# A change to a kernel

A Trainium2 kernel in raw Bass. Each change is traced through the code before it is run; then its result is given, and at the end why.

## The inputs

From the reference program:

~~~python
D_MODEL = 1024
BATCH = 1
SEQ = 256
DEPTH = 2
N_A_LAYERS = DEPTH // 2
N_B_LAYERS = DEPTH - N_A_LAYERS
N_DENSE = (DEPTH + 1) // 2
N_MOE = DEPTH // 2
CONV_K = 31
N_HEADS = 16
HEAD_DIM = D_MODEL // N_HEADS
MOBA_BLOCK = 256
MOBA_TOPK = 3
Q_CHUNK = 32
D_FF = ((8 * D_MODEL // 3 + 255) // 256) * 256
N_EXPERTS = 8
TOP_K_EXPERTS = 2
D_FF_EXPERT = 7 * D_MODEL // 2
ALPHA = (2.0 * DEPTH) ** 0.25
BETA = (8.0 * DEPTH) ** -0.25
LN_EPS = 1e-5
NEG_INF = -1e30
ADA_INIT = 0.5
DEPTH_2 = 1
CHUNK = 64
N_PREV_CHUNKS = 8
BAND = (N_PREV_CHUNKS + 1) * CHUNK
HEAD_DIM_2 = 64
N_HEADS_ATTN = 8
N_HEADS_RWKV = 8
D_ATTN = N_HEADS_ATTN * HEAD_DIM_2
D_RWKV = N_HEADS_RWKV * HEAD_DIM_2
REL_CLIP = 128
DECAY_LORA = 64
AAA_LORA = 64
MV_LORA = 32
GATE_LORA = 160
N_GROUPS = 4
EXPERTS_PER_GROUP = 8
N_EXPERTS_2 = N_GROUPS * EXPERTS_PER_GROUP
TOP_K_IN_GROUP = 2
D_EXPERT = 256
D_PLE = 256
DEEPNORM_ALPHA = (2 * DEPTH_2) ** 0.25
DEEPNORM_BETA = (8 * DEPTH_2) ** -0.25
Q0 = 0
def setup_inputs(seed=0):
    out = dict(first_inputs(seed))
    for name, value in second_inputs(seed + 1).items():
        if name != "x":
            out[name + "_2"] = value
    return out
def setup_inputs(seed=0):
    import zlib
    import numpy as np
    out = dict(_drawn_inputs(seed))
    spreads = {}
    factors = {'ada_b': 3.056,
     'conv_in_b': 4.486,
     'conv_dw_b': 4.397,
     'conv_norm_b': 5.362,
     'conv_out_b': 3.159,
     'kv_ada_b': 4.901,
     'router_b': 2.863,
     'rel_bias_2': 36.92,
     'decay_up_2': 7.658,
     'aaa_base_2': 6.919,
     'k_k_2': 54.183,
     'k_a_2': 8.0,
     'r_k_2': 3.43,
     'gn_g_2': 29.677,
     'gn_b_2': 38.956,
     'router_grp_bias_2': 8.0,
     'router_exp_bias_2': 21.713,
     'w_branch_attn_2': 2.682}
    for name, (base, spread) in spreads.items():
        noise = np.random.default_rng([zlib.crc32(name.encode()), seed]).standard_normal(out[name].shape)
        drawn = base * np.exp(spread * noise) if base else spread * noise
        out[name] = jnp.asarray(drawn.astype(out[name].dtype))
    for name, factor in factors.items():
        out[name] = (out[name] * factor).astype(out[name].dtype)
    return out
~~~

## The kernel

This version passes the check below. Parts that the changes do not touch are left out, as marked.

~~~python
import math
from contextlib import ExitStack
import concourse.bass as bass
from concourse import mybir
F32 = mybir.dt.float32
F32R = mybir.dt.float32r
I32 = mybir.dt.int32
ALU = mybir.AluOpType
ACT = mybir.ActivationFunctionType
AX = mybir.AxisListType.X
P = 128
UNIT = 2048
PE_BLOCKS = 3
SLOTS = 128
RAW, SPLIT = 6, 3
# ... lines 16 to 36 left out
        self.t, self.eng, self.name = tally, eng, name
        self.stage = "start"
        self.last = None
    def tick(self, label=None):
        name = f"{self.name} {self.stage}"
        self.t.count[name] = self.t.count.get(name, 0) + 1
        self.last = (name, self.t.count[name])
        if label:
            self.t.mark(label, *self.last)
        return self.t.sem(name)
    def own(self):
        return self.t.sem(self.last[0]), self.last[1]
# ... lines 49 to 71 left out
def block_pair(nc, A, out, known):
    D, S = 1024, A["x"].shape[1]
# ... lines 74 to 87 left out
    def add(key, w, c0, cols=256, kt=KT, split=True, r0=0):
# ... lines 89 to 181 left out
    with ExitStack() as ctx:
# ... lines 183 to 206 left out
        ident = sb("ident", [P, P])
# ... lines 208 to 221 left out
        before = sb("before", [P, P])
# ... lines 223 to 239 left out
        m_iu = sb("m_iu", [P, P])[:, :]
# ... lines 241 to 263 left out
        def take(pe, job, group="A"):
            i = T.rot.get(group, 0)
            T.rot[group] = i + 1
            b = GROUPS[group][i % len(GROUPS[group])]
            if T.occupant.get(b):
                pe.eng.wait_ge(*T.at("ev " + T.occupant[b]))
            T.occupant[b] = job
            T.banks[job] = b
            return bank[b]
# ... lines 273 to 296 left out
        m_su, m_sl16, m_d16 = (alibi[:, P * i:P * i + P] for i in range(3))
        m_o32, m_o64, m_d64 = prF[:, 1024:1152], prTF[:, 1024:1152], uF[:, 2048:2176]
        four = lambda t: t.rearrange("p (i n) -> p i n", i=4)
        bc4 = lambda m: m.unsqueeze(1).to_broadcast([P, 4, P])
        rt_, kt_, bt_, at_ = tA[:, 0:4, :], tA[:, 4:8, :], tC[:, 4:8, :], tD[:, 0:4, :]
# ... lines 302 to 305 left out
        XA = by_h(flat(tB)[:, 0:1024]), XA2[:, :, :]
        ArbT = by_h(uF[:, 0:1024]), ArbT2[:, :, :]
        ArkT = by_h(uF[:, 1024:2048]), ArkT2[:, :, :]
        ZV = ZV1, ZV2[:, :]
        rF = flat(relb)
        mS = (prF[:, 0:512], prTF[:, 0:512]), (rF[:, 0:512], rF[:, 512:1024])
        mAt = prF[:, 512:1024], rF[:, 1024:1536]
        mSt = prTF[:, 512:1024], rF[:, 1536:2048]
# ... lines 314 to 361 left out
        def attention(pe, name, heads, Q, K, V, between=None):
            mm = nc.tensor.matmul
            bank_o = {}
            for i in range(heads + 3):
                if i < heads:
                    h = i
                    b = take(pe, f"{name} s {h}")
                    k, r = h // 2, slice(64 * (h % 2), 64 * (h % 2) + 64)
                    pe.eng.wait_ge(*T.at(f"{name} qT {k // 2}"))
                    pe.eng.wait_ge(*T.at(f"{name} kT {k // 2}"))
                    mm(b[:, 0:P], Q[r, k, 0:P], K[r, k, 0:P], start=True, stop=True)
                    mm(b[:, P:3 * P], Q[r, k, P:S], K[r, k, :], start=True, stop=True).then_inc(pe.tick(f"mm {name} s {h}"), 1)
                if between:
                    between(i)
                if 2 <= i < heads + 2:
                    h = i - 2
                    b = take(pe, f"{name} pT {h}", "B")
                    pe.eng.wait_ge(*T.at(f"{name} p {h}"))
                    for c in range(3):
                        last = nc.tensor.transpose(b[:, c * P:(c + 1) * P], pr[:, h % 3, c * P:(c + 1) * P],
                                                   ident[:, :])
                    last.then_inc(pe.tick(f"mm {name} pT {h}"), 1)
                if i >= 3:
                    h = i - 3
                    k, r = h // 2, slice(64 * (h % 2), 64 * (h % 2) + 64)
                    if h % 2 == 0:
                        bank_o[k] = take(pe, f"{name} o {k}", "C")
                    b = bank_o[k]
                    pe.eng.wait_ge(*T.at(f"{name} pT {h}"))
                    pe.eng.wait_ge(*T.at(f"{name} v"))
                    hs = slice(64 * h, 64 * h + 64)
                    mm(b[r, 0:S], V[:, 0, hs], prT[:, h % 3, 0:2 * P], start=True, stop=False,
                       skip_group_check=True)
                    mm(b[r, P:S], V[:, 1, hs], prT[:, h % 3, 2 * P:3 * P], start=False, stop=True,
                               skip_group_check=True).then_inc(pe.tick(f"mm {name} o {h}"), 1)
        def rwkv_pe(pe):
            mm = nc.tensor.matmul
            pe.stage = "rwkv"
            def job(name, body, waits=(), group="A"):
                b = take(pe, name, group)
                for label in waits:
                    pe.eng.wait_ge(*T.at(label))
                body(b).then_inc(pe.tick("mm " + name), 1)
            def each(n, one):
                def body(b):
                    for i in range(n):
                        last = one(b, i)
                    return last
                return body
            pe.eng.wait_ge(*T.at("lora landed"))
            for j in range(2):
                blk = lambda w, i: w[:, (2 * j + i) * P:(2 * j + i + 1) * P]
                job(f"zw {j}", each(2, lambda b, i: mm(b[:, i * S:(i + 1) * S], blk(du[0:64, :], i),
                                                           tB[0:64, 7, :], start=True, stop=True)), ["tanh w"])
                job(f"za {j}", each(2, lambda b, i: mm(b[:, i * S:(i + 1) * S], blk(du[64:P, :], i),
                                                           tB[64:P, 4, :], start=True, stop=True)), ["mix 7"])
                def gate(b, i):
                    mm(b[:, i * S:(i + 1) * S], blk(gu1, i), tB[:, 5, :], start=True, stop=False)
                    return mm(b[:, i * S:(i + 1) * S], blk(gu2, i), tB[:, 6, :], start=False, stop=True)
                job(f"gg {j}", each(2, gate), ["sigmoid g"])
            pe.eng.wait_ge(*T.at("chunk masks"))
            for a in range(TT):
                job(f"vtok {a}", each(4, lambda b, i: nc.tensor.transpose(
                    b[:, i * P:(i + 1) * P], tB[:, i, a * P:(a + 1) * P], ident[:, :])), ["mix 7"])
            for name, tile, w in (("ss", lambda k: tC[:, k, :], "k squared"), ("rk", lambda k: tC[:, k, :], "r k")):
                for j in range(2):
                    job(f"{name} {j}", each(2, lambda b, i: mm(b[:, i * S:(i + 1) * S], m_d64,
                                                                   tile(2 * j + i), start=True, stop=True)), [w])
            pe.eng.wait_ge(*T.at("decayed"))
            f4 = lambda t: (lambda i: t[:, i * P:(i + 1) * P])
            def prod(l, rr):
                return each(4, lambda b, i: mm(b[:, i * P:(i + 1) * P], l(i), rr(i), start=True, stop=True))
            def tok(a):
                cs = slice(a * P, (a + 1) * P)
# ... lines 436 to 449 stand in the diff
                job(f"S2 {n} 0", prod(f4(mSt[q]), f4(mS[q][0])), group=f"q{q}")
                job(f"S2t {n} 0", prod(f4(mS[q][0]), f4(mSt[q])), group=f"q{q}")
            def zv(a, q):
                n = f"{a} {q}"
                pe.eng.wait_ge(*T.at(f"Mak {n}"))
                pe.eng.wait_ge(*T.at("Vtok"))
# ... lines 456 to 464 stand in the diff
                power = mS[q][(lev + 1) % 2]
                if lev < 2:
                    job(f"S2 {n} {lev + 1}", prod(f4(mSt[q]), f4(power)), group=f"q{q}")
                if lev < 1:
                    job(f"S2t {n} {lev + 1}", prod(f4(power), f4(mSt[q])), group=f"q{q}")
                pe.eng.wait_ge(*T.at(f"TX {n} {lev}"))
                job(f"XS {n} {lev}", prod(f4(power), lambda i: XA[a][:, 2 * i + q, :]), group=f"q{q}")
            def turn_x(a, q, o):
                n = f"{a} {q}"
                pe.eng.wait_ge(*T.at(f"TX {n} {3 + o}"))
                job(f"TR {n} {o}", each(4, lambda b, i: nc.tensor.transpose(
                    b[:, i * P:(i + 1) * P], XA[a][:, 2 * i + q, :], ident[:, :])), group=f"q{q}")
            def joined(a, q, o):
                n = f"{a} {q}"
                pe.eng.wait_ge(*T.at(f"off {n} {o}"))
                pe.eng.wait_ge(*T.at(f"ev TR {n} {o}"))
                job(f"Q {n} {o}", prod(f4(mSt[q]), f4(mT[q])), group=f"q{q}")
            def joined_x(a, q, o):
                n = f"{a} {q}"
                pe.eng.wait_ge(*T.at(f"ev Q {n} {o}"))
                job(f"XQ {n} {o}", prod(f4(mS[q][0]), lambda i: XA[a][:, 2 * i + q, :]), group=f"q{q}")
            by_chunk = lambda c: (slice(64 * (c % 2), 64 * (c % 2) + 64), slice(64 * c, 64 * c + 64))
            of_head = lambda h: (slice(64 * (h % 2), 64 * (h % 2) + 64), h // 2, slice(64 * h, 64 * h + 64))
            def state_p(c):
                b0, t64 = by_chunk(c)
                pe.eng.wait_ge(*T.at(f"S {c}"))
                b = [take(pe, f"P {c} {q}", f"q{q}") for q in range(2)]
                for h in range(HEADS2):
                    r, i, _ = of_head(h)
                    last = mm(b[h % 2][b0, 64 * i:64 * i + 64], at_[r, i, t64], Sc[r, i, :], start=True, stop=True)
                    if h >= HEADS2 - 2:
                        last.then_inc(pe.tick(f"mm P {c} {h % 2}"), 1)
            def state_u(c):
                b0, _ = by_chunk(c)
                a = c // 2
                if c % 2 == 0:
                    for q in range(2):
                        pe.eng.wait_ge(*T.at(f"TX {a} {q} 5"))
                        pe.eng.wait_ge(*T.at(f"ev ZV {a} {q}"))
                if c:
                    pe.eng.wait_ge(*T.at(f"P {c}"))
                src = Pm if c else ZV[0]
                job(f"U {c}", each(8, lambda b, h: mm(b[b0, 64 * h:64 * h + 64], XA[a][b0, h, b0],
                                                      src[b0, 64 * h:64 * h + 64], start=True, stop=True)), group="state")
            def state_s(c):
                b0, _ = by_chunk(c)
                a = c // 2
                pe.eng.wait_ge(*T.at(f"U {c}"))
                pe.eng.wait_ge(*T.at(f"tok {a}"))
                def body(b, h):
                    r, i, hs = of_head(h)
                    o = b[r, 64 * i:64 * i + 64]
                    mm(o, ktok[b0, hs], Vtok[b0, a, hs], start=True, stop=False, skip_group_check=True)
                    return mm(o, btok[b0, hs], U[b0, hs], start=False, stop=True, skip_group_check=True)
                job(f"S {c}", each(8, body), group="state")
            def out_block(a, h):
                return ps_y[a][64 * (h % 2):64 * (h % 2) + 64, (h // 2) * P:(h // 2 + 1) * P]
            ps_y = {}
            def y_v(a):
                ps_y[a] = take(pe, f"ys {a}", "y")
                for q in range(2):
                    pe.eng.wait_ge(*T.at(f"Ark {a} {q}"))
                for h in range(HEADS2):
                    mm(out_block(a, h), Vtok[:, a, 64 * h:64 * h + 64], ArkT[a][:, h, :], start=h < 2, stop=False,
                       skip_group_check=True)
            def y_s(c):
                _, t64 = by_chunk(c)
                a = c // 2
                pe.eng.wait_ge(*T.at(f"S {c}"))
                for h in range(HEADS2):
                    r, i, _ = of_head(h)
                    o = ps_y[a][r, i * P + 64 * (c % 2):i * P + 64 * (c % 2) + 64]
                    mm(o, Sc[r, i, :], rt_[r, i, t64], start=False, stop=False,
                       skip_group_check=True).then_inc(pe.tick(f"mm ys {c}"), 1)
            def y_u(a):
                for q in range(2):
                    pe.eng.wait_ge(*T.at(f"Arb {a} {q}"))
                pe.eng.wait_ge(*T.at(f"U {2 * a + 1}"))
                for h in range(HEADS2):
                    last = mm(out_block(a, h), U[:, 64 * h:64 * h + 64], ArbT[a][:, h, :], start=False, stop=True,
# ... lines 545 to 558 stand in the diff
            for o in range(2):
# ... lines 560 to 576 stand in the diff
            level(1, 0, 1)
            state_s(1)
            level(1, 1, 1)
            level(1, 0, 2)
            level(1, 1, 2)
            y_v(0)
            y_s(1)
            turn_x(1, 0, 0)
            turn_x(1, 1, 0)
            y_u(0)
            joined(1, 0, 0)
            joined(1, 1, 0)
            tok(1)
            joined_x(1, 0, 0)
            joined_x(1, 1, 0)
            state_p(2)
            turn_x(1, 0, 1)
            turn_x(1, 1, 1)
            y_v(1)
            joined(1, 0, 1)
            joined(1, 1, 1)
            y_s(2)
            joined_x(1, 0, 1)
            joined_x(1, 1, 1)
            state_u(2)
            state_s(2)
            state_p(3)
            y_s(3)
            state_u(3)
            y_u(1)
            for name, tile, w in (("gm", lambda k: yT[:, k, :], "y 1"), ("gv", lambda k: GhF[:, k, :], "y squared")):
                for j in range(2):
                    job(f"{name} {j}", each(2, lambda b, i: mm(b[:, i * S:(i + 1) * S], m_d64,
                                                                   tile(2 * j + i), start=True, stop=True)), [w])
        def rwkv_act(act):
            run = nc.scalar.activation
            act.stage = "rwkv"
            act.eng.wait_ge(*T.at("mix 7"))
            run(tB[0:64, 7, :], tB[0:64, 4, :], ACT.Tanh).then_inc(act.tick("tanh w"), 1)
            run(tB[:, 5:7, :], tB[:, 5:7, :], ACT.Sigmoid).then_inc(act.tick("sigmoid g"), 1)
            for j in range(2):
                act.eng.wait_ge(*T.at(f"mm zw {j}"))
                for i in range(2):
                    run(tC[:, 2 * j + i, :], ps(f"zw {j}")[:, i * S:(i + 1) * S], ACT.Sigmoid,
                                 bias=col("decay_base_2", 2 * j + i)).then_inc(act.tick(f"ev zw {j}"), 1)
                act.eng.wait_ge(*T.at(f"mm za {j}"))
                for i in range(2):
                    run(tC[:, 4 + 2 * j + i, :], ps(f"za {j}")[:, i * S:(i + 1) * S], ACT.Sigmoid,
                                 bias=col("aaa_base_2", 2 * j + i)).then_inc(act.tick(f"ev za {j}"), 1)
                act.eng.wait_ge(*T.at(f"mm gg {j}"))
                run(gg[:, 2 * j:2 * j + 2, :], ps(f"gg {j}")[:, :].rearrange("p (k t) -> p k t", k=2),
                             ACT.Copy).then_inc(act.tick(f"ev gg {j}"), 1)
            T.mark("w a g", *act.last)
            for a in range(TT):
                act.eng.wait_ge(*T.at(f"mm vtok {a}"))
                run(Vtok[:, a, :], ps(f"vtok {a}")[:, :], ACT.Copy).then_inc(act.tick(f"ev vtok {a}"), 1)
            T.mark("Vtok", *act.last)
            act.eng.wait_ge(*T.at("k k_k"))
            act.eng.wait_ge(*T.at("ld done"))
            run(tC[:, 0:4, :], tD[:, 0:4, :], ACT.Square).then_inc(act.tick("k squared"), 1)
            act.eng.wait_ge(*T.at("norm2"))
            run(tC[:, 0:4, :], tC[:, 0:4, :], ACT.Sqrt).then_inc(act.tick("norm"), 1)
            act.eng.wait_ge(*T.at("L done"))
            act.eng.wait_ge(*T.at("mm wa 1.1"))
            run(GhF[:, 0:4, :], four(uF[:, 0:1024]), ACT.Exp).then_inc(act.tick(), 1)
            run(GhF[:, 4:8, :], four(uF[:, 0:1024]), ACT.Exp, scale=-1.0).then_inc(act.tick(), 1)
            run(four(uF[:, 1024:2048]), four(uF[:, 1024:2048]), ACT.Exp).then_inc(act.tick(), 1)
# ... lines 644 to 647 left out
            def tok(a):
                for name, dst in (("ktok", ktok), ("btok", btok)):
# ... lines 650 to 652 left out
                    run(dst, ps(f"{name} {a}")[:, :], ACT.Copy).then_inc(act.tick(f"ev {name} {a}"), 1)
                T.mark(f"tok {a}", *act.last)
            def zv(a, q):
                n = f"{a} {q}"
                act.eng.wait_ge(*T.at(f"mm ZV {n}"))
                dst = ZV[a].rearrange("p (i q v) -> p i q v", i=4, q=2)[:, :, q, :]
                run(dst, ps(f"ZV {n}")[:, 0:256].rearrange("p (i v) -> p i v", i=4), ACT.Copy)\
                    .then_inc(act.tick(f"ev ZV {n}"), 1)
            def square(a, q, lev):
                n = f"{a} {q}"
                act.eng.wait_ge(*T.at(f"mm S2 {n} {lev}"))
                run(mS[q][(lev + 1) % 2], ps(f"S2 {n} {lev}")[:, :], ACT.Copy)\
                    .then_inc(act.tick(f"ev S2 {n} {lev}"), 1)
                if lev < 2:
                    act.eng.wait_ge(*T.at(f"mm S2t {n} {lev}"))
                    run(mSt[q], ps(f"S2t {n} {lev}")[:, :], ACT.Copy).then_inc(act.tick(f"ev S2t {n} {lev}"), 1)
# ... lines 669 to 673 left out
            def joined(a, q, o):
                n = f"{a} {q}"
                act.eng.wait_ge(*T.at(f"mm Q {n} {o}"))
                run(mS[q][0], ps(f"Q {n} {o}")[:, :], ACT.Copy).then_inc(act.tick(f"ev Q {n} {o}"), 1)
            def state_u(c):
                b0 = slice(64 * (c % 2), 64 * (c % 2) + 64)
# ... lines 680 to 684 left out
            def y_out(a):
                act.eng.wait_ge(*T.at(f"mm yu {a}"))
                run(yT[:, :, a * P:(a + 1) * P], four(ps(f"ys {a}")[:, :]), ACT.Copy).then_inc(act.tick(f"ev ys {a}"), 1)
# ... lines 688 to 717 left out
                             ACT.Sqrt, scale=1.0 / 64, bias=eps[:, 1:2]).then_inc(act.tick(f"ev gv {j}"), 1)
            T.mark("y std", *act.last)
            act.eng.wait_ge(*T.at("y out"))
            run(Gh[:, 0:4, :], yT, ACT.Copy).then_inc(act.tick("Gh wb"), 1)
        def rwkv_dve(dve):
            tt, ts, stt = nc.vector.tensor_tensor, nc.vector.tensor_scalar, nc.vector.scalar_tensor_tensor
            dve.stage = "rwkv"
            dve.eng.wait_ge(*T.at("w a g"))
            dve.eng.wait_ge(*T.at("routing constants"))
            for j in range(2):
                s = slice(2 * j, 2 * j + 2)
                ts(tC[:, s, :], tC[:, s, :], -math.exp(-0.5), None, ALU.mult).then_inc(dve.tick(), 1)
            dve.eng.wait_ge(*T.at("mix 7"))
            for k in range(4):
                ts(tD[:, k, :], tA[:, 4 + k, :], col("k_k_2", k), None, ALU.mult).then_inc(dve.tick(), 1)
            T.mark("k k_k", *dve.last)
            dve.eng.wait_ge(*dve.own())
            for k in range(4):
                for c in range(4):
                    cs = slice(64 * c, 64 * c + 64)
                    nc.vector.tensor_tensor_scan(uF[:, 256 * k + 64 * c:256 * k + 64 * c + 64],
                                                          ones[:, 0:64], tC[:, k, cs], 0.0, ALU.mult, ALU.add).then_inc(dve.tick(), 1)
            dve.eng.wait_ge(*dve.own())
            tt(four(uF[:, 1024:2048]), four(uF[:, 0:1024]), tC[:, 0:4, :], ALU.subtract).then_inc(dve.tick("L done"), 1)
            T.mark("ld done", *dve.last)
            for j in range(2):
                dve.eng.wait_ge(*T.at(f"mm ss {j}"))
                ts(tC[:, 2 * j:2 * j + 2, :], ps(f"ss {j}")[:, :].rearrange("p (k t) -> p k t", k=2),
                            1e-24, None, ALU.max).then_inc(dve.tick(f"ev ss {j}"), 1)
            T.mark("norm2", *dve.last)
            dve.eng.wait_ge(*T.at("norm"))
            nc.vector.reciprocal(tC[:, 0:4, :], tC[:, 0:4, :]).then_inc(dve.tick(), 1)
            dve.eng.wait_ge(*dve.own())
            tt(tD[:, 0:4, :], tD[:, 0:4, :], tC[:, 0:4, :], ALU.mult).then_inc(dve.tick(), 1)
            dve.eng.wait_ge(*dve.own())
            for k in range(4):
                ts(tC[:, k, :], tC[:, 4 + k, :], 1.0, col("k_a_2", k), ALU.subtract, ALU.mult).then_inc(dve.tick(), 1)
            dve.eng.wait_ge(*dve.own())
            tt(tC[:, 4:8, :], tC[:, 4:8, :], tD[:, 0:4, :], ALU.mult).then_inc(dve.tick(), 1)
            dve.eng.wait_ge(*dve.own())
            for k in range(4):
                stt(tA[:, 4 + k, :], tC[:, k, :], 1.0, tA[:, 4 + k, :], ALU.add, ALU.mult).then_inc(dve.tick(), 1)
            dve.eng.wait_ge(*dve.own())
            for k in range(4):
                stt(tC[:, k, :], tA[:, 4 + k, :], col("r_k_2", k), tA[:, k, :], ALU.mult, ALU.mult).then_inc(dve.tick(), 1)
            T.mark("r k", *dve.last)
            dve.eng.wait_ge(*dve.own())
            dve.eng.wait_ge(*T.at("exps"))
            tt(rt_, rt_, GhF[:, 0:4, :], ALU.mult).then_inc(dve.tick(), 1)
            tt(kt_, kt_, GhF[:, 4:8, :], ALU.mult).then_inc(dve.tick(), 1)
            tt(bt_, bt_, GhF[:, 4:8, :], ALU.mult).then_inc(dve.tick(), 1)
            stt(at_.rearrange("p k t -> p (k t)"), at_.rearrange("p k t -> p (k t)"), -1.0,
                         uF[:, 1024:2048], ALU.mult, ALU.mult).then_inc(dve.tick(), 1)
            T.mark("decayed", *dve.last)
            for j in range(2):
                s = slice(2 * j, 2 * j + 2)
                dve.eng.wait_ge(*T.at(f"mm rk {j}"))
                dve.eng.wait_ge(*T.at("mm rk 1"))
                tt(tC[:, s, :], tB[:, s, :], ps(f"rk {j}")[:, :].rearrange("p (k t) -> p k t", k=2),
                            ALU.mult).then_inc(dve.tick(f"ev rk {j}"), 1)
            nc.vector.memset(Sc, 0.0).then_inc(dve.tick("S 0"), 1)
            dve.eng.wait_ge(*T.at("chunk masks"))
            dve.eng.wait_ge(*T.at("ev vtok 1"))
            by_head = lambda t, q: t.rearrange("p (i q) t -> p i q t", q=2)[:, :, q, :]
            def masked(a, q, job, dst, mask):
                n = f"{job} {a} {q}"
# ... lines 784 to 800 stand in the diff
                tt(x, x, four(ps(job)[:, :]), ALU.add).then_inc(dve.tick("ev " + job), 1)
                T.mark(f"TX {a} {q} {mark}", *dve.last)
            def off(a, q, o):
                tt(four(mSt[q]), four(mAt[q]), bc4((m_o32, m_o64)[o]), ALU.mult).then_inc(dve.tick(f"off {a} {q} {o}"), 1)
            def state_p(c):
                b0 = slice(64 * (c % 2), 64 * (c % 2) + 64)
                for q in range(2):
                    dve.eng.wait_ge(*T.at(f"mm P {c} {q}"))
                    dve.eng.wait_ge(*T.at(f"ev ZV {c // 2} {q}"))
                    part = lambda t: t.rearrange("p (i q v) -> p i q v", i=4, q=2)[b0, :, q, :]
                    tt(part(Pm), four(ps(f"P {c} {q}")[b0, 0:256]), part(ZV[c // 2]), ALU.add)                        .then_inc(dve.tick(f"ev P {c} {q}"), 1)
                T.mark(f"P {c}", *dve.last)
            def state_s(c):
                dve.eng.wait_ge(*T.at(f"mm S {c}"))
                if c:
                    dve.eng.wait_ge(*T.at(f"mm ys {c}"))
                tt(Sc, Sc, four(ps(f"S {c}")[:, 0:256]), ALU.add).then_inc(dve.tick(f"ev S {c}"), 1)
                dve.eng.wait_ge(*dve.own())
# ... lines 819 to 832 stand in the diff
                for q in range(2):
                    add(a, q, f"XS {a} {q} 2", 3)
                    off(a, q, 0)
                if a:
                    state_s(1)
                for o in range(2):
                    for q in range(2):
                        add(a, q, f"XQ {a} {q} {o}", 4 + o)
                        if o == 0:
                            off(a, q, 1)
                    if a and o == 0:
                        state_p(2)
            state_s(2)
            state_p(3)
            for j in range(2):
                o = yT[:, 2 * j:2 * j + 2, :].rearrange("p k t -> p (k t)")
                dve.eng.wait_ge(*T.at(f"mm gm {j}"))
                dve.eng.wait_ge(*T.at("mm gm 1"))
                stt(o, ps(f"gm {j}")[:, :], -1.0 / 64, o, ALU.mult, ALU.add).then_inc(dve.tick(f"ev gm {j}"), 1)
            T.mark("y centred", *dve.last)
            dve.eng.wait_ge(*T.at("y std"))
            nc.vector.reciprocal(GhF[:, 4:8, :], GhF[:, 4:8, :]).then_inc(dve.tick(), 1)
            dve.eng.wait_ge(*dve.own())
            tt(yT, yT, GhF[:, 4:8, :], ALU.mult).then_inc(dve.tick(), 1)
            dve.eng.wait_ge(*dve.own())
            for k in range(4):
                ts(yT[:, k, :], yT[:, k, :], col("gn_g_2", k), col("gn_b_2", k), ALU.mult, ALU.add).then_inc(dve.tick(), 1)
            dve.eng.wait_ge(*dve.own())
            tt(yT, yT, bonus, ALU.add).then_inc(dve.tick(), 1)
            dve.eng.wait_ge(*dve.own())
            tt(yT, yT, gg, ALU.mult).then_inc(dve.tick("y out"), 1)
            dve.eng.wait_ge(*T.at("Gh wb"))
            tt(Gh[:, 4:8, :], yT, Gh[:, 0:4, :].bitcast(F32), ALU.subtract).then_inc(dve.tick("Gl wb"), 1)
        def bank_view(b):
            return b[:, :].rearrange("p (a c) -> p a c", a=TT)
        gather_order = []
        for k in range(KT):
            gather_order.append((0, "hi", k))
            if k >= 3:
                gather_order.append((0, "lo", k - 3))
        gather_order += [(0, "lo", k) for k in range(KT - 3, KT)]
        gather_order += [(1, part, k) for k in range(KT) for part in ("hi", "lo")]
        gather_bank = lambda i: (i + 4) % 8
        gate_bank, value_bank = (lambda n: n % 2), (lambda n: 2 + n % 2)
        TURN, DOWN, SPARE = 4, 5, 7
        turn_bank = [DOWN, DOWN + 1, SPARE, SPARE]
        def tok_parts(m, j):
            s = (split_before[m.first] + 2) % SPLIT
            both = [ring[:, s, :].rearrange("p (a d) -> p a d", a=TT) for ring in (ring_hi, ring_lo)]
            b = bank_view(ps(f"{m.name} tok {j}"))
            if m.G == 1:
                return [t[:, :, 256 * j:256 * j + 256] for t in both] + [b]
            h, q = 512 * (j // 2), slice(64 * (j % 2), 64 * (j % 2) + 64)
            return [t[:, :, h:h + 512].rearrange("p a (k q) -> p a q k", k=4)[:, :, q, :] for t in both] + \
                [b.rearrange("p a (q k) -> p a q k", k=4)]
        def moe_end_banks(m):
            p = 1 - (m.N - 1) % 2
            return [gate_bank(p), value_bank(p), SPARE, gate_bank(1 - p)]
        def moe_pe(pe, m, H):
            mm, eng, nm = nc.tensor.matmul, pe.eng, m.name
            U, SB = m.first, split_before[m.first]
            tok = [ring[:, (SB + 2) % SPLIT, :].rearrange("p (a d) -> p a d", a=TT) for ring in (ring_hi, ring_lo)]
            n_log = m.E + (m.groups if m.groups > 1 else 0)
            b = take(pe, nm + " logits")
            pe.eng.wait_ge(*T.at(f"{nm} router landed"))
            for a in range(TT):
# ... lines 899 to 903 left out
            for j in range(4):
                b = take(pe, f"{nm} tok {j}")
                for a in range(TT):
                    for k in range(2):
                        last = nc.tensor.transpose(b[:, (2 * a + k) * P:(2 * a + k + 1) * P],
                                                   H[:, 2 * j + k, a * P:(a + 1) * P], ident[:, :])
                last.then_inc(pe.tick(f"mm {nm} tok {j}"), 1)
            b = take(pe, nm + " count", "B")
# ... lines 912 to 963 left out
            def turn(n):
# ... lines 965 to 967 left out
                for k in range(4):
                    last = nc.tensor.transpose(bank[TURN][:, k * P:(k + 1) * P], hid[n % 2][:, k * P:(k + 1) * P],
                                               ident[:, :])
                last.then_inc(pe.tick(f"mm {nm} turn {n}"), 1)
            def down(n):
# ... lines 973 to 979 left out
                for h in range(2):
                    i = m.unit(n, 4 + h)
                    wh, wl = (w.rearrange("p (k n) -> p k n", n=D) for w in halves(i))
                    for c in range(2):
                        o, ns = bank[DOWN + c][:, :], slice(512 * c, 512 * c + 512)
# ... lines 985 to 1001 left out
            def turn_sel(q):
# ... lines 1003 to 1006 left out
                for i in range(2):
                    for a in range(TT):
                        last = nc.tensor.transpose(bank[turn_bank[q]][:, i * S + a * P:i * S + a * P + P],
                                                   psel[:, a, (2 * q + i) * P:(2 * q + i + 1) * P].bitcast(F32),
                                                   ident[:, :])
# ... lines 1012 to 1054 left out
        def moe_act(act, m):
# ... lines 1056 to 1086 left out
            for j in range(4):
                act.eng.wait_ge(*T.at(f"mm {nm} tok {j}"))
                dst, _, src = tok_parts(m, j)
                run(dst, src, ACT.Copy).then_inc(act.tick(f"{nm} tok_hi {j}"), 1)
# ... lines 1091 to 1136 left out
        def moe_dve(dve, m):
# ... lines 1138 to 1161 left out
            def rank(src, n, k, dst):
# ... lines 1163 to 1174 left out
                nc.vector.tensor_reduce(dst, w1.rearrange("p g e j -> p (g e) j"), AX, ALU.add).then_inc(dve.tick(), 1)
# ... lines 1176 to 1222 left out
            for hf in range(2):
                cs = slice(512 * hf, 512 * hf + 512)
                for a in range(TT):
                    ts(psel[:, a, cs], slots[:, cs], rmax[:, a, 7:8], None, ALU.is_equal).then_inc(dve.tick(), 1)
                dve.eng.wait_ge(*dve.own())
                for a in range(TT):
                    stt(psel[:, a, cs], slots[:, cs], rmax[:, a, 0:1], psel[:, a, cs].bitcast(F32),
                        ALU.is_equal, ALU.add).then_inc(dve.tick(), 1)
                T.mark(f"{nm} psel {hf}", *dve.last)
            for j in range(4):
                dve.eng.wait_ge(*T.at(f"{nm} tok_hi {j}"))
                hi_, dst, src = tok_parts(m, j)
                tt(dst, src, hi_.bitcast(F32), ALU.subtract).then_inc(dve.tick(f"ev {nm} tok {j}"), 1)
# ... lines 1236 to 1280 left out
            def hidden(n):
# ... lines 1282 to 1287 left out
                for e in range(512 // w):
                    cs = slice(e * w, (e + 1) * w)
                    i = 0 if m.G == 1 else 2 * (n % 2) + e
                    stt(hid[n % 2][:, cs], gate_act[n % 2][:, cs], ge[:, g, i:i + 1], src[:, cs],
# ... lines 1292 to 1340 left out
        def rest_sp(sp, m, w_gate, w_up, w_down):
            eng, R = sp.eng, lambda what: T.sem(f"{m.name}_rest_{what}")
            per, total = rest_chunks(eng, m)
            with when_full(sp, m):
                with eng.Fori(0, m.E) as e:
                    with eng.Fori(0, per) as c:
                        n = e * per + c
                        eng.wait_ge(R("dve"), n * 7 + 1)
                        for h in range(2):
                            eng.dma_start(rest_w[:, 4 * h:4 * h + 4, :], w_gate(e, slice(512 * h, 512 * h + 512), c))\
                               .then_inc(R("load"), 16)
                        eng.wait_ge(R("pe"), n * 4 + 2)
                        for h in range(2):
                            eng.dma_start(rest_w[:, 4 * h:4 * h + 4, :], w_up(e, slice(512 * h, 512 * h + 512), c))\
# ... lines 1355 to 1358 left out
        def rest_pe(pe, m, H):
            mm, eng, R = nc.tensor.matmul, pe.eng, lambda what: T.sem(f"{m.name}_rest_{what}")
            per, total = rest_chunks(eng, m)
            with when_full(pe, m):
                if H is tD:
                    eng.wait_ge(R("h"), KT)
                with eng.Fori(0, total) as n:
                    eng.wait_ge(R("dve"), n * 7 + 1)
                    for a in range(TT):
                        last = mm(bank[2][:, a * P:(a + 1) * P], rest_col[:, a, :], ident[:, :], start=True, stop=True)
# ... lines 1369 to 1449 left out
        def conv_pool(pool):
            pool.eng.wait_ge(*T.at("ev cols 1"))
            for n, (k, i) in enumerate(pe_taps):
# ... lines 1453 to 1456 left out
                nc.gpsimd.tensor_scalar(diag[k, i], ident[:, :], col("conv_dw_w", k, i), None, ALU.mult)\
# ... lines 1458 to 1468 left out
        def softmax_exp(act, name, heads, dst, between=None):
            run = nc.scalar.activation
            for i in range(heads + 3):
# ... lines 1472 to 1488 left out
                if i >= 3 and (i - 3) % 2 == 1:
                    k = (i - 3) // 2
                    act.eng.wait_ge(*T.at(f"mm {name} o {2 * k + 1}"))
                    run(dst[:, k, :], ps(f"{name} o {k}")[:, 0:S], ACT.Copy).then_inc(act.tick(f"hi {name} o {k}"), 1)
# ... lines 1493 to 1531 left out
        def _(eng):
            sp = Engine(T, eng, "sp")
            def small_load(label, dst, src):
                eng.dma_start(dst, src).then_inc(T.sem(label), 16)
# ... lines 1536 to 1603 left out
            for n, (key, split, kt, c, src) in enumerate(units):
# ... lines 1605 to 1632 left out
                if src is None:
                    for h in range(2):
                        part = moe_src[n][h]
                        dst = ring_raw[:, n % RAW, 1024 * h:1024 * h + 1024]
                        if len(part.shape) == 3:
                            dst = dst.rearrange("p (k n) -> p k n", k=part.shape[1])
                        eng.dma_start(dst, part).then_inc(raw_landed[n % RAW], 16)
                    continue
                dst = view(ring_raw, n % RAW, kt, c)
                half = kt // 2
                for h in range(2):
                    eng.dma_start(dst[:, h * half:(h + 1) * half, :], src[:, h * half:(h + 1) * half, :])\
# ... lines 1645 to 1651 left out
        def _(eng):
# ... lines 1653 to 1655 left out
            eng.memset(ident[:, :], 0.0).then_inc(pool.tick(), 1)
            pool.eng.wait_ge(*pool.own())
            eng.affine_select(out=ident[:, :], in_=ident[:, :], compare_op=ALU.not_equal, fill=1.0,
                                        base=0, pattern=[[-1, P]], channel_multiplier=1).then_inc(pool.tick("ident"), 1)
# ... lines 1660 to 1698 left out
            for m, sign, op, n in ((m_su, 1, ALU.is_gt, 64), (m_sl16, -1, ALU.is_gt, 16), (m_iu, 1, ALU.is_ge, 64)):
# ... lines 1700 to 1704 left out
            eng.memset(m_d16, 1.0).then_inc(pool.tick(), 1)
            keep_blocks(m_d16, 16)
# ... lines 1707 to 1720 left out
            eng.tensor_tensor(m_o32, m_o32, m_d16, ALU.subtract).then_inc(pool.tick("chunk masks"), 1)
        @block.tensor
        def _(eng):
# ... lines 1724 to 1735 left out
            def columns(key, job, Xh, Xl, fresh=None):
# ... lines 1737 to 1739 left out
                banks = [take(pe, i) for i in jobs]
                ready(n)
                wh, wl = weights(n)
                for blk in range(c // P):
                    o = banks[blk // 2][:, (blk % 2) * S:(blk % 2 + 1) * S]
                    for k in range(kt):
# ... lines 1746 to 1748 left out
                        cs = slice(blk * P, (blk + 1) * P)
                        mm(o, wh[:, k, cs], Xh[:, k, :], start=(k == 0), stop=False)
                        mm(o, wh[:, k, cs], Xl[:, k, :], start=False, stop=False)
                        last = mm(o, wl[:, k, cs], Xh[:, k, :], start=False, stop=(k == kt - 1))
# ... lines 1753 to 1755 left out
            def rows_of(key, job, Xh, Xl):
                n = at_unit[key]
                b = take(pe, job)
# ... lines 1759 to 1761 left out
                for t in range(TT):
                    o = b[:, t * c:(t + 1) * c]
                    ts = slice(t * P, (t + 1) * P)
# ... lines 1765 to 1770 left out
            def adaptive(l, j, turned):
                n = at_unit[("ada", l, j)]
                if j % 2 == 0:
                    take(pe, f"ada {l} {j // 2}")
# ... lines 1775 to 1794 left out
            def transposes(job, pairs, group="A"):
                b = take(pe, job, group)
                for o, src in pairs:
                    last = nc.tensor.transpose(b[:, o * P:(o + 1) * P], src, ident[:, :])
                last.then_inc(pe.tick("mm " + job), 1)
            def ln_stats(name, z):
                b = take(pe, "ln " + name)
# ... lines 1802 to 1806 left out
                b = take(pe, "lv " + name)
# ... lines 1808 to 1812 left out
            pe.eng.wait_ge(*T.at("ident"))
# ... lines 1814 to 1824 left out
            b = take(pe, "turn first", "B")
# ... lines 1826 to 1834 left out
            b2 = take(pe, "turn rest", "B")
            rest = lambda l, p: b2[:, 4 * (p - 4):4 * (p - 4) + 4]
            for what, which in conv_order:
# ... lines 1838 to 1841 left out
                if i == 0:
                    dw = take(pe, f"dw {k}", "C")
# ... lines 1844 to 1854 left out
            for j in range(4):
                columns(("conv_out", j), f"out0 {j}", Gh, Gl)
                if j == 0:
                    b3 = take(pe, "turn kv", "B")
# ... lines 1859 to 1866 left out
            acc = [take(pe, f"ffn acc {i}", "D") for i in range(4)]
            late = list(range(8))
            def turned(l, p):
                if p % 2 == 0:
                    take(pe, f"turn {l} {p // 2}")
                return bank[T.banks[f"turn {l} {p // 2}"]][:, 4 * (p % 2):4 * (p % 2) + 4]
            def ffn_down(j):
# ... lines 1874 to 1878 left out
                for cb in range(KT):
                    cs = slice(cb * P, (cb + 1) * P)
                    o = acc[cb // 2][:, (cb % 2) * S:(cb % 2 + 1) * S]
                    for k in range(2):
# ... lines 1883 to 1885 left out
                        mm(o, wh[:, k, cs], Gh[:, g, :], start=first, stop=False, skip_group_check=True)
                        mm(o, wh[:, k, cs], Gl[:, g, :], start=False, stop=False, skip_group_check=True)
                        last = mm(o, wl[:, k, cs], Gh[:, g, :], start=False, stop=end, skip_group_check=True)
# ... lines 1889 to 1973 left out
        def _(eng):
            act = Engine(T, eng, "act")
            run = nc.scalar.activation
            def halves_hi(name, dst, src):
                for j in range(4):
                    act.eng.wait_ge(*T.at(f"f {name} {j}"))
                    run(dst[:, 2 * j:2 * j + 2, :], src[:, 2 * j:2 * j + 2, :], ACT.Copy).then_inc(act.tick(f"hi {name} {j}"), 1)
# ... lines 1981 to 1991 left out
            def affine_hi(name, of, dst):
                for k in range(KT):
                    act.eng.wait_ge(*T.at(f"normed {of} {k // 2}"))
                    g, b = affine_of(name, k)
                    run(dst[:, k, :], tA[:, k, :], ACT.Identity, scale=g, bias=b).then_inc(act.tick(f"hi {name} {k}"), 1)
            def affine_odd(name, of, dst, label):
                for k in range(1, KT, 2):
                    act.eng.wait_ge(*T.at(f"normed {of} {k // 2}"))
                    g, b = affine_of(name, k)
                    run(dst[:, k, :], tA[:, k, :], ACT.Identity, scale=g, bias=b).then_inc(act.tick(f"{label} {k}"), 1)
# ... lines 2002 to 2155 left out
            for key, dst, sc in (("q2", Q2, 0.125), ("k2", K2, 1.0)):
                for j in range(2):
                    split_hi(act, at_unit[(key, j)] + 2)
                    act.eng.wait_ge(*T.at(f"mm {key} {j}"))
                    run(dst[:, 2 * j:2 * j + 2, :],
# ... lines 2161 to 2210 left out
        def _(eng):
            dve = Engine(T, eng, "dve")
            tt, ts, stt = nc.vector.tensor_tensor, nc.vector.tensor_scalar, nc.vector.scalar_tensor_tensor
            def halves_lo(name, dst, src, hi):
                for j in range(4):
                    s = slice(2 * j, 2 * j + 2)
                    dve.eng.wait_ge(*T.at(f"hi {name} {j}"))
                    tt(dst[:, s, :], src[:, s, :], hi[:, s, :].bitcast(F32), ALU.subtract).then_inc(dve.tick(), 1)
            def affine_lo(name, f, dst, hi):
                for j in range(4):
# ... lines 2221 to 2223 left out
                    s = slice(2 * j, 2 * j + 2)
                    dve.eng.wait_ge(*T.at(f"hi {name} {2 * j + 1}"))
                    dve.eng.wait_ge(*dve.own())
                    tt(dst[:, s, :], f[:, s, :], hi[:, s, :].bitcast(F32), ALU.subtract).then_inc(dve.tick(f"lo {name} {j}"), 1)
            def affine_even(name, dst, label):
                for k in range(0, KT, 2):
                    g, b = affine_of(name, k)
                    ts(dst[:, k, :], tA[:, k, :], g, b, ALU.mult, ALU.add).then_inc(dve.tick(f"{label} {k}"), 1)
# ... lines 2232 to 2241 left out
            def modulate(name, l, vs, vb, dst):
                dve.eng.wait_ge(*T.at(f"mods {l} {vs}"))
                dve.eng.wait_ge(*T.at(f"mods {l} {vb}"))
                for k in range(KT):
                    ts(dst[:, k, :], xT[:, k, :], mod(l, vs, k), mod(l, vb, k), ALU.mult, ALU.add).then_inc(dve.tick(), 1)
                    T.mark(f"f {name} {k // 2}", *dve.last)
            def ln(name):
                b = ps("ln " + name)
                dve.eng.wait_ge(*T.at(f"mm mean {name}"))
                for h in range(4):
                    s = slice(2 * h, 2 * h + 2)
# ... lines 2253 to 2258 left out
                for h in range(4):
                    s = slice(2 * h, 2 * h + 2)
# ... lines 2261 to 2474 left out
            for j in range(4):
                dve.eng.wait_ge(*T.at(f"gate p {j}"))
                dve.eng.wait_ge(*T.at(f"mm pp.{j}"))
                s = slice(2 * j, 2 * j + 2)
# ... lines 2479 to 2501 left out
        A = {name: nc.dram_tensor(f"in_{name}", arrays[f"in_{name}"].shape,
                                  _mybir.dt.from_np(arrays[f"in_{name}"].dtype), kind="ExternalInput").ap()
             for name in _INS}
# ... lines 2505 to 2510 left out
~~~

## The check

Each version is built for the chip and then run in the instruction-level simulator with its race detector on. The run must end, and the outputs must be finite and agree with the reference within bounds. A version can fail by a data race, a semaphore race, a deadlock, NaN or inf, wrong values, a read of memory that it has not written, or a refusal by the build. The simulator fills memory that was never written with NaN and refuses most reads of bytes that still belong to an earlier tile.

## Change 1, to the kernel above

~~~diff
--- before.py
+++ after.py
@@ -436,14 +436,19 @@
                 for q, (name, src) in enumerate((("ktok", kt_), ("btok", bt_))):
                     job(f"{name} {a}", each(4, lambda b, i: nc.tensor.transpose(
                         b[:, i * P:(i + 1) * P], src[:, i, cs], ident[:, :])), group=f"q{q}")
-            def outer(a, q, name, l, rr):
-                r, cs = slice(64 * q, 64 * q + 64), slice(a * P, (a + 1) * P)
-                job(f"{name} {a} {q}", each(4, lambda b, i: mm(b[:, i * P:(i + 1) * P], l[r, i, cs], rr[r, i, cs],
-                                                               start=True, stop=True)), group=f"q{q}")
-            def strict(a, q):
-                outer(a, q, "At", bt_, at_)
-                outer(a, q, "A", at_, bt_)
-                outer(a, q, "Mak", kt_, at_)
+            def outer(a, name, l, rr):
+                cs = slice(a * P, (a + 1) * P)
+                b = [take(pe, f"{name} {a} {q}", f"q{q}") for q in range(2)]
+                for i in range(4):
+                    for q in range(2):
+                        r = slice(64 * q, 64 * q + 64)
+                        last = mm(b[q][:, i * P:(i + 1) * P], l[r, i, cs], rr[r, i, cs], start=True, stop=True)
+                        if i == 3:
+                            last.then_inc(pe.tick(f"mm {name} {a} {q}"), 1)
+            def strict(a):
+                outer(a, "At", bt_, at_)
+                outer(a, "A", at_, bt_)
+                outer(a, "Mak", kt_, at_)
             def squares(a, q):
                 n = f"{a} {q}"
                 pe.eng.wait_ge(*T.at(f"TX {n} 0"))
@@ -456,9 +461,9 @@
                 job(f"ZV {n}", each(4, lambda b, i: mm(
                     b[:, i * 64:i * 64 + 64], mS[q][1][:, i * P:(i + 1) * P],
                     Vtok[:, a, 128 * i + 64 * q:128 * i + 64 * q + 64], start=True, stop=True)), group=f"q{q}")
-            def reads(a, q):
-                outer(a, q, "Arb", bt_, rt_)
-                outer(a, q, "Ark", kt_, rt_)
+            def reads(a):
+                outer(a, "Arb", bt_, rt_)
+                outer(a, "Ark", kt_, rt_)
             def level(a, q, lev):
                 n = f"{a} {q}"
                 pe.eng.wait_ge(*T.at(f"S2 {n} {lev}"))
@@ -545,14 +550,12 @@
                               skip_group_check=True)
                 last.then_inc(pe.tick(f"mm yu {a}"), 1)
             tok(0)
-            strict(0, 0)
-            strict(0, 1)
+            strict(0)
             squares(0, 0)
             zv(0, 0)
             squares(0, 1)
             zv(0, 1)
-            reads(0, 0)
-            reads(0, 1)
+            reads(0)
             for lev in range(3):
                 level(0, 0, lev)
                 level(0, 1, lev)
@@ -560,17 +563,15 @@
                 for step in (turn_x, joined, joined_x):
                     step(0, 0, o)
                     step(0, 1, o)
-            strict(1, 0)
+            strict(1)
             state_u(0)
-            strict(1, 1)
             squares(1, 0)
             zv(1, 0)
             state_s(0)
             squares(1, 1)
             zv(1, 1)
-            reads(1, 0)
+            reads(1)
             state_p(1)
-            reads(1, 1)
             level(1, 0, 0)
             state_u(1)
             level(1, 1, 0)
@@ -784,17 +785,21 @@
                 dve.eng.wait_ge(*T.at("mm " + n))
                 tt(dst, four(ps(n)[:, :]), bc4(mask), ALU.mult).then_inc(dve.tick("ev " + n), 1)
                 T.mark(n, *dve.last)
-            def strict(a, q):
-                masked(a, q, "At", four(mAt[q]), m_su)
+            def strict(a):
+                for q in range(2):
+                    masked(a, q, "At", four(mAt[q]), m_su)
+                    dve.eng.wait_ge(*dve.own())
+                    tt(four(mSt[q]), four(mAt[q]), bc4(m_d16), ALU.mult).then_inc(dve.tick(), 1)
                 dve.eng.wait_ge(*dve.own())
-                tt(four(mSt[q]), four(mAt[q]), bc4(m_d16), ALU.mult).then_inc(dve.tick(), 1)
-                masked(a, q, "A", four(mS[q][0]), m_sl16)
-                dve.eng.wait_ge(*dve.own())
-                tt(by_head(XA[a], q), four(mSt[q]), bc4(ident[:, :]), ALU.add).then_inc(dve.tick(f"TX {a} {q} 0"), 1)
-                masked(a, q, "Mak", four(mS[q][1]), m_su)
-            def reads(a, q):
-                masked(a, q, "Arb", by_head(ArbT[a], q), m_iu)
-                masked(a, q, "Ark", by_head(ArkT[a], q), m_iu)
+                for q in range(2):
+                    masked(a, q, "A", four(mS[q][0]), m_sl16)
+                    tt(by_head(XA[a], q), four(mSt[q]), bc4(ident[:, :]), ALU.add).then_inc(dve.tick(f"TX {a} {q} 0"), 1)
+                for q in range(2):
+                    masked(a, q, "Mak", four(mS[q][1]), m_su)
+            def reads(a):
+                for name, dst in (("Arb", ArbT[a]), ("Ark", ArkT[a])):
+                    for q in range(2):
+                        masked(a, q, name, by_head(dst, q), m_iu)
             def add(a, q, job, mark):
                 x = by_head(XA[a], q)
                 dve.eng.wait_ge(*T.at("mm " + job))
@@ -819,14 +824,12 @@
                 tt(Sc, Sc, eLC[:, :, c].unsqueeze(2).to_broadcast([P, 4, 64]),
                             ALU.mult).then_inc(dve.tick(f"S {c + 1}"), 1)
             for a in range(TT):
-                strict(a, 0)
-                strict(a, 1)
+                strict(a)
                 if a:
                     state_s(0)
-                reads(a, 0)
+                reads(a)
                 if a:
                     state_p(1)
-                reads(a, 1)
                 for lev in range(2):
                     add(a, 0, f"XS {a} 0 {lev}", lev + 1)
                     add(a, 1, f"XS {a} 1 {lev}", lev + 1)
~~~

### Trace

1. The hunks, in order.
 - PE `outer`: loses its `q` argument, takes one bank from `q0` and one from `q1`, and alternates the two 64-row halves over i = 0..3. `strict(a)` follows it.
 - PE `reads(a)`: Arb for both q, then Ark for both q.
 - PE schedule for a = 0: `strict(0)` and `reads(0)` replace the paired calls.
 - PE schedule for a = 1: `strict(1)` comes wholly before `state_u(0)`, and `reads(1)` wholly before `state_p(1)`.
 - DVE `strict(a)`: At and mSt for both q, one own wait, then A and XA for each q, then Mak for each q. `reads(a)` has name outside and q inside.
 - DVE loop: `strict(a)`, `state_s(0)`, `reads(a)`, `state_p(1)`.

2. New `outer`, run for At with a = 0. The two takes give b[0] and b[1]. The order is i=0 q=0 (rows 0-63, b[0] columns 0-127), i=0 q=1 (rows 64-127, b[1] columns 0-127), and so on to i=3, columns 384-511. Each output is 128 fp32 columns, so four fill exactly one 2 KiB bank. Operands `l[r, i, cs]` and `rr[r, i, cs]` share start partition 0 or 64, as in the old form.

3. Do two row tiles meet in one bank? The Trainium skill, on PSUM, warns that two TensorE writes from different row tiles of one tiling mode into one bank and quadrant collide. Within `outer`, rows 0-63 write only b[0] and rows 64-127 only b[1]. The GROUPS lists are left out. The unchanged `state_p` also holds `b = [take(pe, f"P {c} {q}", f"q{q}") for q in range(2)]` and alternates h % 2 between two row halves, so two live banks from these groups are already required there. That shows the intended use, though it does not prove disjointness for every rotation.

4. Can such a bank still be in use? `pe.eng.wait_ge(*T.at("ev " + T.occupant[b]))` waits for the previous occupant's eviction, which followed its matmul increment. Both takes come before either matmul, and each is met by an eviction of an older job. No collision is shown by the printed lines.

5. Increments. With `if i == 3`, q=0's matmul ticks `mm At 0 0` and the next ticks `mm At 0 1`. Tick n and tick n+1 go to one stage semaphore of one engine. Matmuls complete in program order by the Trainium skill's TensorE page, so the q=0 tick covers b[0]'s i=0..2. When DVE starts on b[0], PE may still write b[1] at i=3; those are different banks. `start=True, stop=True` on every matmul means that interleaving cuts no accumulation.

6. DVE `strict(a)`, own dependencies. At 0 writes mAt[0]; own wait; mSt[0] reads mAt[0]. At 1 writes mAt[1]; own wait; mSt[1] reads it. The outer `dve.eng.wait_ge(*dve.own())` then covers mSt[1], and mSt[0] earlier. XA for q = 0 and q = 1 reads only mSt[q], both visible. The removed own wait after A also used to cover A, but XA does not read mS[q][0]. Nothing on DVE is read stale.

7. Does PE see A before `squares`? `squares` waits on `TX n 0`, the tick of the XA instruction, whose number is one above A's. The DVE queue is strict FIFO and the wait needs the whole count, so mS[q][0] is complete. For q=0 the count is reached before A 1, and S2 0 0 reads only q=0 tiles. mSt[0] is not written again by DVE until `off`.

8. mS[q][1] holds Mak and later the squared matrix. ACT `square(a, q, 0)` writes mS[q][1] after `mm S2`, and Mak comes after TX in both versions. Could ACT overwrite before Mak or ZV? What prevents it is ACT passing `zv(a,q)` (waiting `mm ZV`, which follows PE's wait on `Mak`) first. The ACT call order is left out. The change does delay Mak 0 behind A 1 on DVE; if ACT's order holds, the chain Mak, ZV, `mm ZV`, square is by semaphore and delay does not matter.

9. Reuse at a = 1. DVE writes mSt[q] after `mm At 1 q`. The last PE reads of mSt[q] and mS[q][0] for a=0 are `Q 0 q 1` and `XQ 0 q 1`, issued before `strict(1)`, so in-order matmul completion covers them. mS[q][1] was last read by `XS 0 q 2`, also earlier. ACT's write of mS[q][0] for `Q 0 q 1` was awaited by PE through `ev Q`. XA[1], ArbT[1] and ArkT[1] are tiles other than a=0's, so `state_u(0)`, which reads XA[0] and ZV[0], does not meet the new writes.

10. Deadlock, a = 0. Per group the job sequence is unchanged: tok, At, A, Mak, S2, S2t, ZV, Arb, Ark. DVE's order At0, At1, A0, A1, Mak0, Mak1 equals PE's. Even with one bank per group, the take for A 0 needs `ev At 0 0`, and DVE needs only `mm At 0 0`. Reads match too: Arb0, Arb1, Ark0, Ark1 on both engines.

11. Deadlock, a = 1, first half. PE runs all of `strict(1)`, then U 0. The takes need evictions of a=0's TR, Q and XQ jobs or of `strict(1)` jobs, all of which precede U 0 on PE. `state_u(0)` needs TX 0 q 5 from DVE's a=0 pass. ACT waiting in `state_u` for `mm U 0` blocks no eviction needed by `strict(1)`, since those are by DVE or are older. Then S2/ZV 1 0, S 0, S2/ZV 1 1: TX 1 1 0 and Mak 1 1 precede DVE's `state_s(0)`, so its wait on `mm S 0` holds nobody.

12. Second half. PE: `reads(1)`, then P 1. DVE: `state_s(0)`, four reads, `state_p(1)`. In q1 the jobs become ZV, Arb, Ark, P, S2 in place of ZV, P, Arb, Ark, S2. With three banks, Arb would await S2 1 1 0, Ark S2t, P ZV; with one bank, P awaits `ev Ark 1 1`, which DVE performs before waiting on `mm P 1 0`. `state_p` waits on `S 1`, ticked before the reads. ACT's possible wait on U 1 comes after evictions of jobs already issued. No cycle closes.

13. State path. `U 1` needs `P 1`, produced before DVE's first `add` as before. Sc is written by `state_s(0)` before P 1 reads it, and next by `state_s(1)`, which waits `mm S 1` and `mm ys 1`, both after P 1 on PE. `y_v(0)` and `y_v(1)` wait Ark labels; `y_u` waits Arb labels. Every name that `ps(n)` looks up survives.

14. Weighing. Values are the same products and masks in another order. The riskiest new access is the paired `outer` writing two banks from two row tiles; it closes on separate `q0` and `q1` takes, each behind `ev`. What remains open is the unseen GROUPS table and ACT order, and the printed lines give no fault from them. The forecast is a pass.

Verdict before the run: it passes the check (chance of passing: 90 in 100).

### Result

The version passed the check. It also gave the right result on a Trainium2 chip.

## Why change 1 passed

A near version failed with a data race:

~~~text
RaceCondition: Single-core race (core 0)
READ(relb_57) without proper synchronization with prior op WRITE(relb_57) which is DVE instruction #1269, but this READ is only synchronized with DVE instructions through #1268.
Prior Instruction I-23453 : DVE TensorTensor wait:S[dve_rwkv]>=50 out=[dt.float32@relb_57_set+1536:[[2048, 128], [1, 512]]] in=[dt.float32@relb_57_set+1024:[[2048, 128], [1, 512]], dt.float32@alibi_set+256:[[384, 128], [0, 4], [1, 128]]] op=AluOpType.mult  update:S[dve_rwkv]++1
[cut]
~~~

From that version to this one:

~~~diff
--- before.py
+++ after.py
@@ -791,4 +791,5 @@
                     dve.eng.wait_ge(*dve.own())
                     tt(four(mSt[q]), four(mAt[q]), bc4(m_d16), ALU.mult).then_inc(dve.tick(), 1)
+                dve.eng.wait_ge(*dve.own())
                 for q in range(2):
                     masked(a, q, "A", four(mS[q][0]), m_sl16)
~~~

The version could most easily have broken in DVE `strict(a)`. `tt(four(mSt[q]), four(mAt[q]), bc4(m_d16), ALU.mult)` writes mSt[1] as the last act of the first loop. The second loop reads it in `tt(by_head(XA[a], q), four(mSt[q]), ...)`. The `dve.eng.wait_ge(*dve.own())` between the loops waits for that last write.

The near version lacks only this line. Its message names the write: output `relb_57_set+1536` is mSt[1] (`rF[:, 1536:2048]`), input +1024 is mAt[1], and `alibi_set+256` is `m_d16`. The write waits for `S[dve_rwkv]>=50`, so its own increment makes 51. The reader's instruction is cut off. It is likely the XA add for q = 1, synchronized only through #1268, likely the At 1 mask one instruction earlier. mSt[0] was already covered by the inner wait after At 1.

In the kernel before the change, the wait after `masked(a, q, "A", ...)` protected the same read. The deciding rule is the message's: a same-engine DVE read needs a wait or an explicit drain covering the write. The Trainium skill's VectorE page agrees that the DRAIN after every DVE op does not make such a read safe. It also reports that one intervening DVE op removed the measured staleness, and here A 0, XA 0 and A 1 intervene. Harm from the near version on a chip was not run.

The trace in hindsight. The forecast was right. Step 6 decided it: "The outer `dve.eng.wait_ge(*dve.own())` then covers mSt[1], and mSt[0] earlier", exactly the access that the near version's message names.

Step 12's q1 order, ZV, Arb, Ark, P, S2 in place of ZV, P, Arb, Ark, S2, recounts correctly. Step 14 ranked the paired `outer` as the riskiest access; the near run shows a race at the mSt[1] read instead.

Steps 3, 8, 11 and 12 rested partly on the left-out GROUPS table or ACT call order. The passing run settles these doubts for this version: no bank collision, no early ACT overwrite of mS[q][1], and no deadlock. The correct chip run agrees.

To carry over. When per-half DVE work is regrouped into phase loops, check for each tile read in the later loop that a wait or an explicit drain covering its last write comes before the read. The wait inside the earlier loop covers the previous half's write but not the final one.
